# A change to a kernel

A Trainium2 kernel in raw Bass. Each change is traced through the code before it is run; then its result is given, and at the end why.

## The inputs

From the reference program:

~~~python
D_MODEL = 1024
BATCH = 1
SEQ = 1024
DEPTH = 2
N_MIXERS = 2
N_MLA = (DEPTH + 1) // 2
N_LRU = DEPTH // 2
MLA_HEADS = 8
QK_NOPE_DIM = 128
QK_ROPE_DIM = 64
V_HEAD_DIM = 128
Q_LORA_RANK = 384
KV_LORA_RANK = 256
ROPE_THETA = 10000.0
Q_BLOCK = 128
ATTN_SCALE = 1.0 / math.sqrt(QK_NOPE_DIM + QK_ROPE_DIM)
LRU_WIDTH = D_MODEL
LRU_BLOCKS = 8
LRU_BLOCK_SIZE = LRU_WIDTH // LRU_BLOCKS
CONV_WIDTH = 4
LRU_C = 8.0
FFN_HIDDEN = 4 * D_MODEL
NORM_EPS = 1e-6
kernel_name = "hybrid_mla_rglru_sandwich_trunk"
_drawn_inputs = setup_inputs
def setup_inputs(seed: int = 0) -> dict:
    key = jax.random.key(seed)
    ks = jax.random.split(key, 24)
    f32 = jnp.float32
    def nrm(k, shape, fan_in):
        return jax.random.normal(k, shape, f32) * (fan_in ** -0.5)
    def gain(k, shape):
        return 1.0 + 0.05 * jax.random.normal(k, shape, f32)
    x = jax.random.normal(ks[0], (BATCH, SEQ, D_MODEL), f32)
    positions = jnp.broadcast_to(jnp.arange(SEQ, dtype=jnp.int32), (BATCH, SEQ))
    mla_in = Q_LORA_RANK + KV_LORA_RANK + QK_ROPE_DIM
    u = jax.random.uniform(ks[14], (N_LRU, LRU_WIDTH), f32, 0.9, 0.999)
    s0 = u ** (1.0 / LRU_C)
    lam = jnp.log(s0) - jnp.log1p(-s0)
    return {
        "x": x,
        "positions": positions,
        "mix_pre_norm": gain(ks[1], (DEPTH, D_MODEL)),
        "mix_post_norm": gain(ks[2], (DEPTH, D_MODEL)),
        "ffn_pre_norm": gain(ks[3], (DEPTH, D_MODEL)),
        "ffn_post_norm": gain(ks[4], (DEPTH, D_MODEL)),
        "mla_w_in": nrm(ks[5], (N_MLA, D_MODEL, mla_in), D_MODEL),
        "mla_q_norm": gain(ks[6], (N_MLA, Q_LORA_RANK)),
        "mla_kv_norm": gain(ks[7], (N_MLA, KV_LORA_RANK)),
        "mla_w_uq": nrm(ks[8], (N_MLA, Q_LORA_RANK, MLA_HEADS * (QK_NOPE_DIM + QK_ROPE_DIM)), Q_LORA_RANK),
        "mla_w_ukv": nrm(ks[9], (N_MLA, KV_LORA_RANK, MLA_HEADS * (QK_NOPE_DIM + V_HEAD_DIM)), KV_LORA_RANK),
        "mla_w_o": nrm(ks[10], (N_MLA, MLA_HEADS * V_HEAD_DIM, D_MODEL), MLA_HEADS * V_HEAD_DIM),
        "lru_w_in": nrm(ks[11], (N_LRU, D_MODEL, 2 * LRU_WIDTH), D_MODEL),
        "lru_conv_w": nrm(ks[12], (N_LRU, CONV_WIDTH, LRU_WIDTH), CONV_WIDTH),
        "lru_conv_b": 0.01 * jax.random.normal(ks[13], (N_LRU, LRU_WIDTH), f32),
        "lru_w_a": nrm(ks[15], (N_LRU, LRU_BLOCKS, LRU_BLOCK_SIZE, LRU_BLOCK_SIZE), LRU_BLOCK_SIZE),
        "lru_b_a": 0.01 * jax.random.normal(ks[16], (N_LRU, LRU_WIDTH), f32),
        "lru_w_x": nrm(ks[17], (N_LRU, LRU_BLOCKS, LRU_BLOCK_SIZE, LRU_BLOCK_SIZE), LRU_BLOCK_SIZE),
        "lru_b_x": 0.01 * jax.random.normal(ks[18], (N_LRU, LRU_WIDTH), f32),
        "lru_lambda": lam,
        "lru_w_out": nrm(ks[19], (N_LRU, LRU_WIDTH, D_MODEL), LRU_WIDTH),
        "ffn_w_up": nrm(ks[20], (DEPTH, D_MODEL, FFN_HIDDEN), D_MODEL),
        "ffn_w_down": nrm(ks[21], (DEPTH, FFN_HIDDEN, D_MODEL), FFN_HIDDEN),
    }
def setup_inputs(seed=0):
    import zlib
    import numpy as np
    out = dict(_drawn_inputs(seed))
    spreads = {}
    factors = {'lru_conv_b': 4.212, 'lru_b_a': 63.146, 'lru_b_x': 24.706}
    for name, (base, spread) in spreads.items():
        noise = np.random.default_rng([zlib.crc32(name.encode()), seed]).standard_normal(out[name].shape)
        drawn = base * np.exp(spread * noise) if base else spread * noise
        out[name] = __import__('jax').numpy.asarray(drawn.astype(out[name].dtype))
    for name, factor in factors.items():
        out[name] = (out[name] * factor).astype(out[name].dtype)
    return out
~~~

## The kernel

This version passes the check below. Parts that the changes do not touch are left out, as marked.

~~~python
from collections import namedtuple
from contextlib import ExitStack
import numpy as np
import concourse.bass as bass
from concourse import mybir
F32 = mybir.dt.float32
F32R = mybir.dt.float32r
BF16 = mybir.dt.bfloat16
I32 = mybir.dt.int32
ACT = mybir.ActivationFunctionType
ALU = mybir.AluOpType
AX = mybir.AxisListType
P = 128
D = 1024
SEQ = 1024
TB = SEQ // P
KT = D // P
HALF = 512
# ... lines 19 to 22 left out
QK, KK = QRANK // P, KVRANK // P
# ... lines 24 to 31 left out
FFN = 4 * D
FG = 4
MLP_GROUPS = FFN // P // FG
CONV = 4
CH = D // P
# ... lines 37 to 39 left out
KB = 1024
# ... lines 41 to 43 left out
AT_W = AT_RAW + 16 * KB
def inverse_frequencies():
    return (ROPE_THETA ** (-np.arange(0, ROPE, 2) / ROPE)).astype(np.float32)
def trunk(nc, x, positions, inv_freq, gains, qkv_gain, w_in_q, w_in_kv, w_heads, w_rope, w_o,
          w_rec, w_gate, w_ax, lru_vec, w_out, w_up, w_down, out):
    base = (nc.sbuf_base + 31) // 32 * 32
    def at(name, shape, dtype, offset):
        return nc.alloc_sbuf_tensor_at(name, [P, *shape], dtype, offset=base + offset)
    with ExitStack() as ctx:
        def sems(stage, *names):
            return namedtuple(stage, names)(*(ctx.enter_context(nc.semaphore(f"{stage}_{n}")) for n in names))
        xs = [nc.dram_tensor(f"x_after_{n}", (TB, P, D), F32, kind="Internal").ap() for n in range(3)]
        ps = ctx.enter_context(nc.psum_tensor("ps", [P, 8, HALF], F32))
# ... lines 57 to 61 left out
        junk = at("junk", [D], BF16, 2048)
        stat = at("stat", [6, 6, TB], F32, 4096)
# ... lines 64 to 68 left out
        stat1 = at("stat1", [3, 2 * TB], F32, 5856)
        hth = at("hth", [KT, SEQ], F32R, AT_HT)
# ... lines 71 to 77 stand in the diff
        def three_passes(pe, dst, wh, wl, xh, xl, first, last):
            pe.matmul(dst, wh, xh, start=first, stop=False)
            pe.matmul(dst, wh, xl, start=False, stop=False)
# ... lines 81 to 120 stand in the diff
                    act.wait_ge(copies, step + 1)
                    act.activation(rows[:, step, :], psf[:, step % 2 * D:step % 2 * D + D], ACT.Copy).then_inc(E.y_ready, 1)
                act.wait_ge(E.y_ready, post(n, step + 1))
                act.wait_ge(E.ss_x, pre(min(n, 3), max(0, step - 1)) if n < 4 else pre(3, TB))
                act.wait_ge(E.ss_y, post(n, step))
                act.activation(junk[:], rows[:, step, :], ACT.Square,
                               accum_out=stat[:, 0, n, step:step + 1]).then_inc(E.ss_y, 1)
            tb = step - 1
            if 0 <= tb < TB and n < 4:
                if n > 0:
                    act.wait_ge(E.x_new, post(n, tb + 1))
                else:
                    act.wait_ge(*x_loaded(n, tb))
# ... lines 134 to 140 stand in the diff
                act.wait_ge(E.turned, pre(n, tb + 1))
                src = psf[:, 2 * D + tb % 2 * D:3 * D + tb % 2 * D].rearrange("p (f t) -> p f t", f=KT)
                act.activation(hth[:, :, tb * P:(tb + 1) * P], src, ACT.Copy).then_inc(E.ht_hi, 1)
        def end_gpsimd(pool, n, step):
            if step < TB and n > 0:
                col = slice(step, step + 1)
                pool.wait_ge(E.ss_y, post(n, step + 1))
                pool.tensor_scalar(stat[:, 1, n, col], stat[:, 0, n, col], 1.0 / D, NORM_EPS, ALU.mult, ALU.add).then_inc(E.var_y, 1)
                pool.wait_ge(E.var_y, post(n, step + 1))
                pool.tensor_tensor(stat[:, 2, n, col], stat[:, 1, n, col], power[:], ALU.pow).then_inc(E.rstd_y, 1)
# ... lines 151 to 157 stand in the diff
                if n < 4:
                    pool.wait_ge(E.ss_x, pre(n, tb + 1))
                    pool.tensor_scalar(stat[:, 4, n, col], stat[:, 3, n, col], 1.0 / D, NORM_EPS, ALU.mult, ALU.add).then_inc(E.var_x, 1)
                    pool.wait_ge(E.var_x, pre(n, tb + 1))
                    pool.tensor_tensor(stat[:, 5, n, col], stat[:, 4, n, col], power[:], ALU.pow).then_inc(E.rstd_x, 1)
        def end_vector(dve, n, step):
            tb = step - 1
            if 0 <= tb < TB and n > 0:
                if tb == 0:
# ... lines 167 to 173 stand in the diff
                    dve.wait_ge(E.gain_in, gains_loaded(n))
                if n == 0:
                    dve.wait_ge(*x_loaded(n, tb))
# ... lines 177 to 184 stand in the diff
                src = psf[:, 2 * D + tb % 2 * D:3 * D + tb % 2 * D].rearrange("p (f t) -> p f t", f=KT)
                dst = slice(tb * P, (tb + 1) * P)
                dve.tensor_tensor(htl[:, :, dst], src, f32(hth[:, :, dst]), ALU.subtract).then_inc(E.ht_lo, 1)
        def end_tensor(pe, n, tb):
            if not 0 <= tb < TB or n == 4:
                return
            pe.wait_ge(E.hn, pre(n, tb + 1))
            if tb >= 2:
                pe.wait_ge(E.ht_lo, pre(n, tb - 1))
            for f in range(KT):
                col = 2 * D + tb % 2 * D + f * P
# ... lines 196 to 202 stand in the diff
        PROJ = {n: sems(f"proj{n}", "raw_in0", "raw_in1", "raw_in2", "raw_in3", "w_hi", "w_lo", "a_hi", "a_lo", "y_done")
                for n in (1, 3)}
        def proj_loads(sp, n, w, chunks):
            q = PROJ[n]
            for k in chunks:
                if k >= 4:
                    sp.wait_ge(q.w_lo, k - 3)
                sp.dma_start(raw[:, k % 4, :], w[k]).then_inc((q.raw_in0, q.raw_in1, q.raw_in2, q.raw_in3)[k % 4], 16)
# ... lines 211 to 227 left out
        def proj_tensor(pe, n):
            q = PROJ[n]
            for step in range(STEPS):
                if step < TB:
# ... lines 232 to 234 left out
                    for k in range(KT):
# ... lines 236 to 239 left out
                        for c in range(D // HALF):
                            dst = ps[:, tb % 2 * 2 + c, :]
                            cut = slice(c * HALF, (c + 1) * HALF)
                            mm = three_passes(pe, dst, hth[:, k, blk], htl[:, k, blk], wo_h[k][:, cut], wo_l[k][:, cut],
                                              k == 0, k == KT - 1)
                    mm.then_inc(q.y_done, 1)
                end_tensor(pe, n, step - 3)
        u_h = at("u_h", [FG, SEQ], F32R, AT_W)
        u_l = at("u_l", [FG, SEQ], F32R, AT_W + 16 * KB)
        dn_h = at("dn_h", [FG, D], F32R, AT_W + 32 * KB)
        dn_l = at("dn_l", [FG, D], F32R, AT_W + 48 * KB)
        up_h = [at(f"up_h{s}", [KT, P], F32R, AT_W + (72 - 8 * s) * KB) for s in range(2)]
        up_l = [at(f"up_l{s}", [KT, P], F32R, AT_W + (76 - 8 * s) * KB) for s in range(2)]
        relu = at("relu", [2, HALF], F32, AT_W + 80 * KB)
        squared = at("squared", [2, HALF], F32, AT_W + 84 * KB)
        MLP = {n: sems(f"mlp{n}", "raw_in0", "raw_in1", "raw_in2", "raw_in3", "w_hi", "w_lo", "up_done", "relu", "sq",
# ... lines 256 to 268 stand in the diff
            def load(src, row, slot, split_before):
                sp.wait_ge(q.w_lo, split_before)
                sp.dma_start(raw[:, slot, :], src[layer, row]).then_inc(ins[slot], 16)
            def group(g, last):
                rows_ = [sp.snap(g * FG + i) for i in range(2, FG + 2)] if not isinstance(g, int) else [g * FG + i for i in range(2, FG + 2)]
                load(w_up, rows_[0], 0, 8 * g + 1)
                load(w_down, rows_[0], 1, 8 * g + 2)
                load(w_up, rows_[1], 2, 8 * g + 3)
                load(w_down, rows_[1], 3, 8 * g + 4)
# ... lines 278 to 285 left out
        def mlp_chunk(n, g, kind, i):
            slot = SLOT[kind, i % FG]
            early = (kind, i) in (("down", 0), ("down", 1))
# ... lines 289 to 291 left out
            return slot, arrived, dn_h[:, i, :], dn_l[:, i, :]
        def mlp_first_up(n, i):
            return i, 16, up_h[i][:].rearrange("p a b -> p (a b)"), up_l[i][:].rearrange("p a b -> p (a b)")
        def split_hi(act, q, chunk):
            slot, arrived, hi, lo = chunk
            act.wait_ge((q.raw_in0, q.raw_in1, q.raw_in2, q.raw_in3)[slot], arrived)
            act.activation(hi, raw[:, slot, 0:hi.shape[1]], ACT.Copy).then_inc(q.w_hi, 1)
        def split_lo(dve, q, chunk, count):
            slot, arrived, hi, lo = chunk
            dve.wait_ge(q.w_hi, count)
# ... lines 302 to 310 stand in the diff
                    act.activation(relu[:, i % 2, :], ps[:, 4 + i % 4, :], ACT.Relu).then_inc(q.relu, 1)
                    act.wait_ge(q.relu, 8 * g + i + 1)
                    act.activation(u_h[:, ft, half * HALF:(half + 1) * HALF], relu[:, i % 2, :], ACT.Square).then_inc(q.u_hi, 1)
# ... lines 314 to 333 stand in the diff
                group(g, False)
                act.wait_ge(q.down_done, 8 * g + 8)
# ... lines 336 to 344 stand in the diff
                    dve.tensor_tensor(u_l[:, ft, cut], squared[:, i % 2, :], f32(u_h[:, ft, cut]), ALU.subtract).then_inc(q.u_lo, 1)
# ... lines 346 to 368 stand in the diff
                for tb in range(TB):
                    add(g, tb, q.y_sum)
            group(MLP_GROUPS - 1, True)
            dve.wait_ge(q.y_sum, 1 + TB * (MLP_GROUPS - 1))
            for step in range(STEPS):
# ... lines 374 to 381 stand in the diff
            pool.memset(rows[:], 0.0).then_inc(q.y_sum, 1)
            def group(g):
                for i in range(2 * FG):
                    pool.wait_ge(q.relu, 8 * g + i + 1)
                    if i >= 2:
                        pool.wait_ge(q.u_lo, 8 * g + i - 1)
                    pool.tensor_tensor(squared[:, i % 2, :], relu[:, i % 2, :], relu[:, i % 2, :], ALU.mult).then_inc(q.sq, 1)
            with pool.Fori(0, MLP_GROUPS - 1) as g:
                group(g)
# ... lines 391 to 399 stand in the diff
                        pe.wait_ge(q.w_lo, 8 * g + (5 if ft == 2 else 7))
                    if i >= 4:
                        pe.wait_ge(q.relu, 8 * g + i - 3)
                    for k in range(KT):
                        mm = three_passes(pe, ps[:, 4 + i % 4, :], up_h[ft % 2][:, k, :], up_l[ft % 2][:, k, :],
                                          hth[:, k, half * HALF:(half + 1) * HALF], htl[:, k, half * HALF:(half + 1) * HALF],
                                          k == 0, k == KT - 1)
                    mm.then_inc(q.up_done, 1)
# ... lines 408 to 431 stand in the diff
                else:
                    pe.wait_ge(E.y_ready, post(n, tb - 1))
            for step in range(STEPS):
                if step < TB:
                    down(MLP_GROUPS - 1, step, last_bank_free)
                if step == 0:
                    pe.wait_ge(q.relu, 8 * MLP_GROUPS)
                end_tensor(pe, n, step - 3)
        wq_h = at("wq_h", [KT, QRANK], F32R, AT_W)
        wq_l = at("wq_l", [KT, QRANK], F32R, AT_W + 12 * KB)
# ... lines 442 to 601 left out
        def mla_in_tensor(pe):
            def turn(i):
# ... lines 604 to 607 left out
                for f in range(tiles):
                    mm = pe.transpose(ps[:, 2 + i % 2, f * P:(f + 1) * P], latent[:, i % 2, f * P:(f + 1) * P], ident[:])
# ... lines 610 to 719 left out
            def project(g, step, j, i):
                n = aux(step, j, i)
                act.wait_ge(B.projected, NPROJ * g + projections(step, j, i))
                act.activation(part_of(step, j, i)[0], aux_src(n), ACT.Copy).then_inc(B.aux_hi, 1)
# ... lines 724 to 768 left out
        def mla_vector(dve):
            def project(g, step, j, i):
                n = aux(step, j, i)
                m = proj_order.index((step, j, i))
                hi, lo = part_of(step, j, i)
                dve.wait_ge(B.aux_hi, len(proj_order) * g + m + 1)
                dve.tensor_tensor(lo, aux_src(n), f32(hi), ALU.subtract).then_inc(B.aux_free, 1)
# ... lines 776 to 786 left out
            with dve.Fori(0, GROUPS) as g:
# ... lines 788 to 818 left out
                for j in range(GH):
                    pending = None
                    for step, i in head_steps(j):
# ... lines 822 to 837 left out
                        elif step == "turn":
# ... lines 839 to 841 left out
                            half, kb, q0 = key_block(i)
# ... lines 843 to 853 left out
        def mla_tensor(pe):
# ... lines 855 to 857 left out
            def project(g, step, j, i):
                n = aux(step, j, i)
                bank_wait(g, n)
                hh, hl = hw_h[j % 2], hw_l[j % 2]
                pe.wait_ge(B.hw_lo, GH * g + j + 1)
                cut = slice(i * HALF, (i + 1) * HALF)
                if step == "q":
                    for k in range(QK):
                        w = slice(k * P, (k + 1) * P)
                        mm = three_passes(pe, aux_src(n), hh[:, w], hl[:, w], cq_h[:, k, cut], cq_l[:, k, cut], k == 0, k == QK - 1)
                elif step == "k":
                    for k in range(KK):
                        w = slice((QK + k) * P, (QK + k + 1) * P)
                        mm = three_passes(pe, aux_src(n), hh[:, w], hl[:, w], ckv_h[:, k, cut], ckv_l[:, k, cut], k == 0, k == KK - 1)
                else:
                    for t in range(4):
                        blk = slice((4 * i + t) * P, (4 * i + t + 1) * P)
                        for k in range(KK):
                            w = slice((QK + KK + k) * P, (QK + KK + k + 1) * P)
                            mm = three_passes(pe, aux_src(n)[:, t * P:(t + 1) * P], ckv_h[:, k, blk], ckv_l[:, k, blk],
                                              hh[:, w], hl[:, w], k == 0, k == KK - 1)
                mm.then_inc(B.projected, 1)
            pe.wait_ge(A.lo, 2 * TB)
            pe.wait_ge(A.k_lo, 2)
            with pe.Fori(0, GROUPS) as g:
                pe.wait_ge(B.rw_lo, g + 1)
                def rope_product(t):
                    bank_wait(g, t)
                    for b in range(2):
                        blk = slice((2 * t + b) * P, (2 * t + b + 1) * P)
                        for k in range(QK):
                            mm = three_passes(pe, aux_src(t)[:, b * 256:(b + 1) * 256], cq_h[:, k, blk], cq_l[:, k, blk],
# ... lines 890 to 892 left out
                for t in range(4):
# ... lines 894 to 896 left out
                    for b in range(2):
# ... lines 898 to 900 left out
                        for h in range(GH):
                            mm = pe.transpose(ps[:, 4 + n % 2, h * P:(h + 1) * P], qsplit[:, b, h].rearrange("p a b -> p (a b)"), ident[:])
# ... lines 903 to 906 left out
                for j in range(GH):
                    qh, ql, kh, kl = qn_h[j % 2], qn_l[j % 2], kn_h[j % 2], kn_l[j % 2]
                    pe.wait_ge(B.aux_free, AUX * g + aux("k", j, 1) + 1)
                    for step, i in head_steps(j):
                        if step in "qkv":
                            project(g, step, j + 1, i)
                        elif step == "scores":
# ... lines 914 to 917 left out
                            for c in range(i // 4 + 1):
# ... lines 919 to 923 left out
                                mm = pe.matmul(dst, qrot[:, j, blk], krot_l[:, keys], start=False, stop=c < i // 4)
                            mm = pe.matmul(ps[:, i % 2 * 2 + c, width - P:width], identr[:], maskr[:], start=False, stop=True)
                            mm.then_inc(B.scores, 1)
                        elif step == "turn":
                            half, kb, q0 = key_block(i)
# ... lines 929 to 931 left out
                            for q in range(q0 // P, 4):
                                mm = pe.transpose(ps[:, 4 + n % 2, q * P:(q + 1) * P], probs[:, q, kb * P:(kb + 1) * P], ident[:])
                            mm.then_inc(B.turned, 1)
                        else:
                            half, kb, q0 = key_block(i)
                            m = 12 * j + i
                            n = aux("out", j, half)
# ... lines 939 to 942 left out
                            mm = three_passes(pe, aux_src(n)[:, q0:HALF], v_h[:, kb, :], v_l[:, kb, :], pt_h[:, m % 2, q0:HALF],
                                              pt_l[:, m % 2, q0:HALF], kb == 0, i in (3, 11))
                            mm.then_inc(B.pv, 1)
# ... lines 946 to 953 stand in the diff
        xc_l = at("xc_l", [SEQ], F32R, AT_W + 14 * KB)
        PAD = CONV - 1
        rec = at("rec", [SEQ + 8], F32, AT_W + 18 * KB)
        o = AT_W + 23 * KB
        xc = at("xc", [SEQ], F32, o)
        gate = at("gate", [SEQ], F32, o + 4 * KB)
# ... lines 960 to 967 left out
        vec = at("vec", [CH, VEC], F32, 6304)
        tilev = at("tilev", [VEC], F32, 6624)
        dtmp = at("dtmp", [5, CH], F32, 6688)
        V_CONV_B, V_B_A, V_B_X, V_LAM, V_DECAY, V_DECAY2 = range(CONV, VEC)
# ... lines 972 to 981 stand in the diff
                sp.wait_ge(L.w_lo, 3 * n + 1)
                sp.dma_start(raw[:, 0, :], w_rec[row]).then_inc(L.raw_in0, 16)
                sp.wait_ge(L.w_lo, 3 * n + 2)
                sp.dma_start(raw[:, 1, :], w_gate[row]).then_inc(L.raw_in1, 16)
                sp.wait_ge(L.w_lo, 3 * n + 3)
                sp.dma_start(raw[:, 2, 0:2 * P], w_ax[row]).then_inc(L.raw_in2, 16)
        LRU_WEIGHTS = {"rec": (0, rec_h, rec_l), "gate": (1, gw_h, gw_l), "ax": (2, ax_h, ax_l)}
        def lru_split_hi(act, n, which):
            slot, hi, lo = LRU_WEIGHTS[which]
            act.wait_ge((L.raw_in0, L.raw_in1, L.raw_in2)[slot], 16 * n + 16)
            act.activation(flat(hi), raw[:, slot, 0:flat(hi).shape[1]], ACT.Copy).then_inc(L.w_hi, 1)
        def lru_split_lo(dve, n, which):
            slot, hi, lo = LRU_WEIGHTS[which]
            dve.wait_ge(L.w_hi, 3 * n + slot + 1)
            dve.tensor_tensor(flat(lo), raw[:, slot, 0:flat(hi).shape[1]], f32(flat(hi)), ALU.subtract).then_inc(L.w_lo, 1)
        BANKS_REC, BANKS_GATE, BANKS_R, BANKS_I = 0, 2, 4, 6
        def pair(b):
            return psf[:, b * HALF:b * HALF + D]
        def tile_vec(k):
            return tilev[:, k:k + 1]
        def lru_scalar(act):
            act.wait_ge(L.vec_in, 16)
# ... lines 1004 to 1010 stand in the diff
                act.activation(rec[:, PAD:PAD + SEQ], pair(BANKS_REC), ACT.Copy).then_inc(L.rec_copied, 1)
                if not last:
                    lru_split_hi(act, n + 1, "rec")
                act.wait_ge(L.conv, CONV * n + CONV)
                act.activation(xc_h[:], xc[:], ACT.Copy).then_inc(L.xc_hi, 1)
                act.wait_ge(L.gate_done, n + 1)
                act.activation(gate[:], pair(BANKS_GATE), ACT.Gelu_apprx_tanh).then_inc(L.gated, 1)
                if not last:
                    lru_split_hi(act, n + 1, "gate")
                act.wait_ge(L.ax_done, n + 1)
                act.activation(rgate[:], pair(BANKS_R), ACT.Sigmoid, bias=tile_vec(V_B_A)).then_inc(L.sigmoid, 1)
                act.activation(igate[:], pair(BANKS_I), ACT.Sigmoid, bias=tile_vec(V_B_X)).then_inc(L.sigmoid, 1)
                act.wait_ge(L.sigmoid, 2 * n + 1)
                act.activation(tanh[:], rgate[:], ACT.Tanh, scale=tile_vec(V_DECAY)).then_inc(L.tanh, 1)
                act.activation(winv[:], rgate[:], ACT.Exp, scale=tile_vec(V_DECAY2)).then_inc(L.estimate, 1)
                act.wait_ge(L.tanh, n + 1)
                act.activation(root[:], tanh[:], ACT.Sqrt, scale=4.0).then_inc(L.root, 1)
                if not last:
                    lru_split_hi(act, n + 1, "ax")
# ... lines 1030 to 1032 left out
        def lru_setup_vector(dve):
# ... lines 1034 to 1046 left out
            for k in range(15, 1, -2):
                after(dve.scalar_tensor_tensor(out=p, in0=p, scalar=1.0 / k, in1=s2, op0=ALU.add, op1=ALU.mult))
            after(dve.scalar_tensor_tensor(out=p, in0=p, scalar=1.0, in1=s, op0=ALU.add, op1=ALU.mult))
            after(dve.tensor_scalar(s, vec[:, :, V_LAM], -1.0, 0.0, ALU.mult, ALU.max))
            after(dve.scalar_tensor_tensor(out=p, in0=p, scalar=2.0, in1=s, op0=ALU.mult, op1=ALU.add))
            after(dve.tensor_scalar(vec[:, :, V_DECAY], p, LRU_C / 2, None, ALU.mult))
            after(dve.tensor_scalar(vec[:, :, V_DECAY2], p, -LRU_C, None, ALU.mult))
# ... lines 1054 to 1060 stand in the diff
                dve.tensor_copy(tilev[:], vec_flat[:, bass.ds(n * VEC, VEC)] if not last else vec_flat[:, n * VEC:(n + 1) * VEC]).then_inc(L.tile_vec, 1)
                dve.wait_ge(L.tile_vec, n + 1)
                dve.wait_ge(L.rec_copied, n + 1)
                dve.tensor_scalar(xc[:], rec[:, PAD:PAD + SEQ], tile_vec(CONV - 1), tile_vec(V_CONV_B), ALU.mult, ALU.add).then_inc(L.conv, 1)
                for k in range(CONV - 1):
                    dve.wait_ge(L.conv, CONV * n + k + 1)
                    dve.scalar_tensor_tensor(out=xc[:], in0=rec[:, k:k + SEQ], scalar=tile_vec(k), in1=xc[:], op0=ALU.mult,
                                             op1=ALU.add).then_inc(L.conv, 1)
# ... lines 1069 to 1099 left out
        def lru_gpsimd(pool):
            pool.wait_ge(MLP[2].down_done, TB * MLP_GROUPS)
            pool.memset(rec[:, 0:PAD], 0.0).then_inc(L.padded, 1)
            def tile(n):
                pool.wait_ge(L.sigmoid, 2 * n + 2)
                pool.tensor_tensor(igate[:], igate[:], xc[:], ALU.mult).then_inc(L.ix, 1)
                pool.wait_ge(L.u, n + 1)
                pool.wait_ge(L.ix, n + 1)
                pool.tensor_tensor(bgate[:], bgate[:], igate[:], ALU.mult).then_inc(L.b, 1)
# ... lines 1109 to 1126 stand in the diff
                    for half in range(2):
# ... lines 1128 to 1136 stand in the diff
        def _(sp):
# ... lines 1138 to 1169 stand in the diff
            end_loads(sp, 4)
            end_sync(sp, 4)
        @block.scalar
        def _(act):
# ... lines 1174 to 1181 left out
            mla_in_scalar(act)
            mla_scalar(act)
# ... lines 1184 to 1202 stand in the diff
        @block.vector
        def _(dve):
# ... lines 1205 to 1209 left out
            mla_in_vector(dve)
            mla_vector(dve)
# ... lines 1212 to 1227 stand in the diff
            pool.memset(mask[:], 0.0).then_inc(C.zeroed, 1)
            pool.memset(power[:], -0.5).then_inc(C.power, 1)
# ... lines 1230 to 1262 left out
def packed(inputs):
# ... lines 1264 to 1275 left out
    ax = np.stack([f("lru_w_a")[0], f("lru_w_x")[0]], axis=2).reshape(CH, P, 2 * P)
    vec = np.concatenate([f("lru_conv_w")[0], f("lru_conv_b"), f("lru_b_a"), f("lru_b_x"), f("lru_lambda")])
    gains = np.stack([f(k)[layer] for layer in range(2)
                      for k in ("mix_pre_norm", "mix_post_norm", "ffn_pre_norm", "ffn_post_norm")])
    up = f("ffn_w_up").reshape(2, KT, P, FFN // P, P).transpose(0, 3, 2, 1, 4).reshape(2, FFN // P, P, KT * P)
# ... lines 1281 to 1309 left out
~~~

## The check

Each version is built for the chip and then run in the instruction-level simulator with its race detector on. The run must end, and the outputs must be finite and agree with the reference within bounds. A version can fail by a data race, a semaphore race, a deadlock, NaN or inf, wrong values, a read of memory that it has not written, or a refusal by the build. The simulator fills memory that was never written with NaN and refuses most reads of bytes that still belong to an earlier tile.

## Change 1, to the kernel above

~~~diff
--- before.py
+++ after.py
@@ -71,7 +71,8 @@
         htl = at("htl", [KT, SEQ], F32R, AT_HT + 32 * KB)
         raw = at("raw", [4, D], F32, AT_RAW)
         rows = at("rows", [TB, D], F32, AT_S)
-        gain = at("gain", [2, D], F32, AT_W + 64 * KB)
+        gain0 = at("gain0", [D], F32, AT_W + 64 * KB)
+        GAIN = 2
         xt = at("xt", [2, D], F32, AT_W + 80 * KB)
         def f32(ap):
             return ap.bitcast(F32)
@@ -81,40 +82,49 @@
             return pe.matmul(dst, wl, xh, start=False, stop=last)
         E = sems("end", "x_in0", "x_in1", "gain_in", "y_ready", "ss_y", "var_y", "rstd_y", "scaled", "x_new", "ss_x", "var_x",
                  "rstd_x", "hn", "turned", "ht_hi", "ht_lo", "x_out0", "x_out1")
+        X_IN = sems("input", *(f"block{tb}" for tb in range(TB)))
         def pre(n, k):
             return TB * n + k
         def post(n, k):
             return TB * (n - 1) + k
         def x_loaded(n, tb):
-            return (E.x_in0, E.x_in1)[tb % 2], 16 * (TB // 2 * n + tb // 2 + 1)
+            if n == 0:
+                return X_IN[tb], 16
+            return (E.x_in0, E.x_in1)[tb % 2], 16 * (TB // 2 * (n - 1) + tb // 2 + 1)
         def x_stored(n, tb):
             return (E.x_out0, E.x_out1)[tb % 2], 16 * (TB // 2 * (n - 1) + tb // 2 + 1)
+        def x_block(n, tb):
+            return rows[:, tb, :] if n == 0 else xt[:, tb % 2, :]
         def gains_loaded(n):
             return 16 * (2 * n + 1 if n < 4 else 2 * n)
         x_src = [x, x, *xs]
         x_dst = [None, *xs, out]
         def end_loads(sp, n):
-            if n > 0:
-                sp.dma_start(gain[:, 0, :], gains[2 * n - 1:2 * n, :].partition_broadcast(P)).then_inc(E.gain_in, 16)
+            if n == 0:
+                sp.dma_start(rows[:, 0, :], x_src[0][0]).then_inc(x_loaded(0, 0)[0], 16)
+                sp.dma_start(gain0[:], gains[0:1, :].partition_broadcast(P)).then_inc(E.gain_in, 16)
+                for tb in range(1, TB):
+                    sp.dma_start(rows[:, tb, :], x_src[0][tb]).then_inc(x_loaded(0, tb)[0], 16)
+                return
+            sp.dma_start(raw[:, GAIN, :], gains[2 * n - 1:2 * n, :].partition_broadcast(P)).then_inc(E.gain_in, 16)
             if n < 4:
-                sp.dma_start(gain[:, 1, :], gains[2 * n:2 * n + 1, :].partition_broadcast(P)).then_inc(E.gain_in, 16)
+                sp.dma_start(raw[:, GAIN + 1, :], gains[2 * n:2 * n + 1, :].partition_broadcast(P)).then_inc(E.gain_in, 16)
             sp.dma_start(xt[:, 0, :], x_src[n][0]).then_inc(E.x_in0, 16)
             sp.dma_start(xt[:, 1, :], x_src[n][1]).then_inc(E.x_in1, 16)
         def end_sync(sp, n):
             for tb in range(TB):
-                x_in, x_out = (E.x_in0, E.x_out0) if tb % 2 == 0 else (E.x_in1, E.x_out1)
-                if n > 0:
-                    sp.wait_ge(E.x_new, post(n, tb + 1))
-                    sp.dma_start(x_dst[n][tb], xt[:, tb % 2, :]).then_inc(x_out, 16)
+                sp.wait_ge(E.x_new, post(n, tb + 1))
+                sp.dma_start(x_dst[n][tb], xt[:, tb % 2, :]).then_inc(x_stored(n, tb)[0], 16)
                 if tb + 2 < TB:
-                    if n > 0:
-                        sp.wait_ge(*x_stored(n, tb))
+                    sp.wait_ge(*x_stored(n, tb))
                     if n < 4:
                         sp.wait_ge(E.hn, pre(n, tb + 1))
-                    sp.dma_start(xt[:, tb % 2, :], x_src[n][tb + 2]).then_inc(x_in, 16)
-            if n > 0:
-                sp.wait_ge(*x_stored(n, TB - 2))
-                sp.wait_ge(*x_stored(n, TB - 1))
+                    sp.dma_start(xt[:, tb % 2, :], x_src[n][tb + 2]).then_inc(x_loaded(n, tb + 2)[0], 16)
+            sp.wait_ge(*x_stored(n, TB - 2))
+            sp.wait_ge(*x_stored(n, TB - 1))
+            if n < 4:
+                sp.wait_ge(E.hn, pre(n, TB))
+        DVE_SUMS = 6
         def end_scalar(act, n, step, copies):
             if step < TB and n > 0:
                 if copies:
@@ -134,7 +144,7 @@
                 act.wait_ge(E.ss_x, pre(n, tb))
                 if n > 0:
                     act.wait_ge(E.ss_y, post(n, min(step + 1, TB)))
-                act.activation(junk[:], xt[:, tb % 2, :], ACT.Square,
+                act.activation(junk[:], x_block(n, tb), ACT.Square,
                                accum_out=stat[:, 3, n, tb:tb + 1]).then_inc(E.ss_x, 1)
             tb = step - 3
             if 0 <= tb < TB and n < 4:
@@ -151,7 +161,7 @@
             tb = step - 1
             if 0 <= tb < TB:
                 col = slice(tb, tb + 1)
-                if n > 0:
+                if 0 < n and tb < DVE_SUMS:
                     pool.wait_ge(*x_loaded(n, tb))
                     pool.wait_ge(E.scaled, post(n, tb + 1))
                     pool.tensor_tensor(xt[:, tb % 2, :], xt[:, tb % 2, :], rows[:, tb, :], ALU.add).then_inc(E.x_new, 1)
@@ -167,7 +177,12 @@
                     dve.wait_ge(E.gain_in, gains_loaded(n))
                 dve.wait_ge(E.rstd_y, post(n, tb + 1))
                 dve.scalar_tensor_tensor(out=rows[:, tb, :], in0=rows[:, tb, :], scalar=stat[:, 2, n, tb:tb + 1],
-                                         in1=gain[:, 0, :], op0=ALU.mult, op1=ALU.mult).then_inc(E.scaled, 1)
+                                         in1=raw[:, GAIN, :], op0=ALU.mult, op1=ALU.mult).then_inc(E.scaled, 1)
+                if tb >= DVE_SUMS:
+                    dve.wait_ge(*x_loaded(n, tb))
+                    dve.wait_ge(E.scaled, post(n, tb + 1))
+                    dve.wait_ge(E.x_new, post(n, tb))
+                    dve.tensor_tensor(xt[:, tb % 2, :], xt[:, tb % 2, :], rows[:, tb, :], ALU.add).then_inc(E.x_new, 1)
             tb = step - 2
             if 0 <= tb < TB and n < 4:
                 if n == 0 and tb == 0:
@@ -177,8 +192,8 @@
                 else:
                     dve.wait_ge(E.x_new, post(n, tb + 1))
                 dve.wait_ge(E.rstd_x, pre(n, tb + 1))
-                dve.scalar_tensor_tensor(out=rows[:, tb, :], in0=xt[:, tb % 2, :], scalar=stat[:, 5, n, tb:tb + 1],
-                                         in1=gain[:, 1, :], op0=ALU.mult, op1=ALU.mult).then_inc(E.hn, 1)
+                dve.scalar_tensor_tensor(out=rows[:, tb, :], in0=x_block(n, tb), scalar=stat[:, 5, n, tb:tb + 1],
+                                         in1=gain0[:] if n == 0 else raw[:, GAIN + 1, :], op0=ALU.mult, op1=ALU.mult).then_inc(E.hn, 1)
             tb = step - 3
             if 0 <= tb < TB and n < 4:
                 dve.wait_ge(E.ht_hi, pre(n, tb + 1))
@@ -196,7 +211,7 @@
                 mm = pe.transpose(psf[:, col:col + P], rows[:, tb, f * P:(f + 1) * P], ident[:])
             mm.then_inc(E.turned, 1)
         STEPS = TB + 3
-        EARLY = 6
+        EARLY = (5, 7)
         aT = at("aT", [KT * SEQ], F32, AT_S)
         wo_h = [at(f"wo_h{k}", [D], F32R, AT_W + 8 * KB * k) for k in range(KT)]
         wo_l = [at(f"wo_l{k}", [D], F32R, AT_W + 8 * KB * k + 4 * KB) for k in range(KT)]
@@ -256,13 +271,16 @@
                        "u_hi", "u_lo", "down_done", "y_sum") for n in (2, 4)}
         SLOT = {("up", 0): 0, ("up", 1): 1, ("down", 0): 2, ("down", 1): 3,
                 ("up", 2): 0, ("down", 2): 1, ("up", 3): 2, ("down", 3): 3}
-        def mlp_loads_first(sp, n, layer):
+        def mlp_loads_first(sp, n, layer, kinds):
             q = MLP[n]
-            sp.dma_start(raw[:, 0, :], w_up[layer, 0]).then_inc(q.raw_in0, 16)
-            sp.dma_start(raw[:, 1, :], w_up[layer, 1]).then_inc(q.raw_in1, 16)
-            sp.dma_start(raw[:, 2, :], w_down[layer, 0]).then_inc(q.raw_in2, 16)
-            sp.dma_start(raw[:, 3, :], w_down[layer, 1]).then_inc(q.raw_in3, 16)
+            if "up" in kinds:
+                sp.dma_start(raw[:, 0, :], w_up[layer, 0]).then_inc(q.raw_in0, 16)
+                sp.dma_start(raw[:, 1, :], w_up[layer, 1]).then_inc(q.raw_in1, 16)
+            if "down" in kinds:
+                sp.dma_start(raw[:, 2, :], w_down[layer, 0]).then_inc(q.raw_in2, 16)
+                sp.dma_start(raw[:, 3, :], w_down[layer, 1]).then_inc(q.raw_in3, 16)
         SPLITS = [("down", 0), ("down", 1), ("up", 2), ("down", 2), ("up", 3), ("down", 3), ("up", 4), ("up", 5)]
+        UP_ORDER = [(0, 0), (1, 0), (0, 1), (1, 1), (2, 0), (2, 1), (3, 0), (3, 1)]
         def mlp_sync(sp, n, layer):
             q = MLP[n]
             ins = (q.raw_in0, q.raw_in1, q.raw_in2, q.raw_in3)
@@ -302,9 +320,9 @@
             dve.tensor_tensor(lo, raw[:, slot, 0:hi.shape[1]], f32(hi), ALU.subtract).then_inc(q.w_lo, 1)
         def mlp_scalar(act, n):
             q = MLP[n]
-            def evacuate(g, ft):
-                for half in range(2):
-                    i = 2 * ft + half
+            def evacuate(g, *numbers):
+                for i in numbers:
+                    ft, half = UP_ORDER[i]
                     act.wait_ge(q.up_done, 8 * g + i + 1)
                     if i >= 2:
                         act.wait_ge(q.sq, 8 * g + i - 1)
@@ -314,20 +332,18 @@
             def group(g, last):
                 split_hi(act, q, mlp_chunk(n, g, *SPLITS[0]))
                 split_hi(act, q, mlp_chunk(n, g, *SPLITS[1]))
-                evacuate(g, 0)
+                evacuate(g, 0, 1, 2)
                 split_hi(act, q, mlp_chunk(n, g, *SPLITS[2]))
                 split_hi(act, q, mlp_chunk(n, g, *SPLITS[3]))
-                evacuate(g, 1)
+                evacuate(g, 3)
                 split_hi(act, q, mlp_chunk(n, g, *SPLITS[4]))
                 split_hi(act, q, mlp_chunk(n, g, *SPLITS[5]))
-                evacuate(g, 2)
+                evacuate(g, 4, 5)
                 if not last:
                     split_hi(act, q, mlp_chunk(n, g, *SPLITS[6]))
-                evacuate(g, 3)
+                evacuate(g, 6, 7)
                 if not last:
                     split_hi(act, q, mlp_chunk(n, g, *SPLITS[7]))
-            act.wait_ge(E.hn, pre(n - 1, TB))
-            split_hi(act, q, mlp_first_up(n, 1))
             act.wait_ge(*x_stored(n - 1, TB - 2))
             act.wait_ge(*x_stored(n - 1, TB - 1))
             with act.Fori(0, MLP_GROUPS - 1) as g:
@@ -336,9 +352,9 @@
             group(MLP_GROUPS - 1, True)
         def mlp_vector(dve, n, early):
             q = MLP[n]
-            def evacuate(g, ft):
-                for half in range(2):
-                    i = 2 * ft + half
+            def evacuate(g, *numbers):
+                for i in numbers:
+                    ft, half = UP_ORDER[i]
                     cut = slice(half * HALF, (half + 1) * HALF)
                     dve.wait_ge(q.sq, 8 * g + i + 1)
                     dve.wait_ge(q.u_hi, 8 * g + i + 1)
@@ -346,23 +362,22 @@
             def group(g, last):
                 split_lo(dve, q, mlp_chunk(n, g, *SPLITS[0]), 8 * g + 3)
                 split_lo(dve, q, mlp_chunk(n, g, *SPLITS[1]), 8 * g + 4)
-                evacuate(g, 0)
+                evacuate(g, 0, 1, 2)
                 split_lo(dve, q, mlp_chunk(n, g, *SPLITS[2]), 8 * g + 5)
                 split_lo(dve, q, mlp_chunk(n, g, *SPLITS[3]), 8 * g + 6)
-                evacuate(g, 1)
+                evacuate(g, 3)
                 split_lo(dve, q, mlp_chunk(n, g, *SPLITS[4]), 8 * g + 7)
                 split_lo(dve, q, mlp_chunk(n, g, *SPLITS[5]), 8 * g + 8)
-                evacuate(g, 2)
+                evacuate(g, 4, 5)
                 if not last:
                     split_lo(dve, q, mlp_chunk(n, g, *SPLITS[6]), 8 * g + 9)
-                evacuate(g, 3)
+                evacuate(g, 6, 7)
                 if not last:
                     split_lo(dve, q, mlp_chunk(n, g, *SPLITS[7]), 8 * g + 10)
             def add(g, tb, signal):
                 dve.wait_ge(q.down_done, 8 * g + tb + 1)
                 ins = dve.tensor_tensor(rows[:, tb, :], psf[:, tb % 2 * D:tb % 2 * D + D], rows[:, tb, :], ALU.add)
                 ins.then_inc(signal, 1)
-            split_lo(dve, q, mlp_first_up(n, 1), 2)
             dve.wait_ge(q.y_sum, 1)
             with dve.Fori(0, MLP_GROUPS - 1) as g:
                 group(g, False)
@@ -374,8 +389,8 @@
                 if step < TB:
                     add(MLP_GROUPS - 1, step, E.y_ready)
                 end_vector(dve, n, step)
-                if step == EARLY:
-                    early()
+                if step in EARLY:
+                    early(EARLY.index(step))
         def mlp_gpsimd(pool, n):
             q = MLP[n]
             pool.wait_ge(E.turned, pre(n - 1, TB))
@@ -391,9 +406,10 @@
             group(MLP_GROUPS - 1)
         def mlp_tensor(pe, n):
             q = MLP[n]
-            def up(g, order):
-                for ft, half in order:
-                    i = 2 * ft + half
+            def up(g):
+                for i, (ft, half) in enumerate(UP_ORDER):
+                    if i in (0, 2):
+                        pe.wait_ge(E.ht_lo, pre(n - 1, TB // 2 * (half + 1)))
                     if ft < 2:
                         pe.wait_ge(q.w_lo, 8 * g + 1 + ft if isinstance(g, int) and g == 0 else 8 * g + ft + 1)
                     else:
@@ -408,24 +424,23 @@
             def down(g, tb, bank_free):
                 blk = slice(tb * P, (tb + 1) * P)
                 if tb == 0:
-                    pe.wait_ge(q.u_lo, 8 * g + 8)
                     pe.wait_ge(q.w_lo, 8 * g + 8)
                 bank_free(tb)
                 for ft in range(FG):
+                    if tb == 0:
+                        pe.wait_ge(q.u_lo, 8 * g + UP_ORDER.index((ft, 1)) + 1)
                     for c in range(D // HALF):
                         cut = slice(c * HALF, (c + 1) * HALF)
                         mm = three_passes(pe, ps[:, tb % 2 * 2 + c, :], u_h[:, ft, blk], u_l[:, ft, blk],
                                           dn_h[:, ft, cut], dn_l[:, ft, cut], ft == 0, ft == FG - 1)
                 mm.then_inc(q.down_done, 1)
-            order = [(ft, half) for ft in range(FG) for half in range(2)]
-            pe.wait_ge(E.ht_lo, pre(n - 1, TB))
             with pe.Fori(0, MLP_GROUPS - 1) as g:
-                up(g, order)
+                up(g)
                 def bank_free(tb):
                     pe.wait_ge(q.y_sum, 8 * g + tb if tb >= 2 else 8 * g + 1)
                 for tb in range(TB):
                     down(g, tb, bank_free)
-            up(MLP_GROUPS - 1, order)
+            up(MLP_GROUPS - 1)
             def last_bank_free(tb):
                 if tb < 2:
                     pe.wait_ge(q.y_sum, 1 + TB * (MLP_GROUPS - 1))
@@ -946,8 +961,8 @@
                 pe.wait_ge(B.aux_free, AUX * g + AUX)
         rec_h = at("rec_h", [KT, P], F32R, AT_W + 72 * KB)
         rec_l = at("rec_l", [KT, P], F32R, AT_W + 76 * KB)
-        gw_h = at("gw_h", [KT, P], F32R, AT_W)
-        gw_l = at("gw_l", [KT, P], F32R, AT_W + 4 * KB)
+        gw_h = at("gw_h", [KT, P], F32R, AT_W + 64 * KB)
+        gw_l = at("gw_l", [KT, P], F32R, AT_W + 68 * KB)
         ax_h = at("ax_h", [2, P], F32R, AT_W + 8 * KB)
         ax_l = at("ax_l", [2, P], F32R, AT_W + 9 * KB)
         xc_h = at("xc_h", [SEQ], F32R, AT_W + 10 * KB)
@@ -972,10 +987,13 @@
         L = sems("lru", "vec_in", "raw_in0", "raw_in1", "raw_in2", "w_hi", "w_lo", "setup", "padded", "tile_vec", "rec_done", "gate_done",
                  "ax_done", "rec_copied", "gated", "conv", "xc_hi", "xc_lo", "sigmoid", "tanh", "estimate", "root", "inv", "decay", "u",
                  "ix", "b", "scan", "out")
-        def lru_loads_first(sp):
-            sp.dma_start(raw[:, 0, :], w_rec[0]).then_inc(L.raw_in0, 16)
-            sp.dma_start(raw[:, 1, :], w_gate[0]).then_inc(L.raw_in1, 16)
-            sp.dma_start(raw[:, 2, 0:2 * P], w_ax[0]).then_inc(L.raw_in2, 16)
+        def lru_loads_first(sp, kinds):
+            if "rec" in kinds:
+                sp.dma_start(raw[:, 0, :], w_rec[0]).then_inc(L.raw_in0, 16)
+            if "gate" in kinds:
+                sp.dma_start(raw[:, 1, :], w_gate[0]).then_inc(L.raw_in1, 16)
+            if "ax" in kinds:
+                sp.dma_start(raw[:, 2, 0:2 * P], w_ax[0]).then_inc(L.raw_in2, 16)
         def lru_sync(sp):
             with sp.Fori(0, CH - 1) as n:
                 row = sp.snap(n + 1)
@@ -1004,7 +1022,6 @@
             act.activation(dtmp[:, 0, :], vec[:, :, V_LAM], ACT.Abs).then_inc(L.setup, 1)
             act.wait_ge(L.setup, 1)
             act.activation(dtmp[:, 1, :], dtmp[:, 0, :], ACT.Exp, scale=-1.0).then_inc(L.setup, 1)
-            lru_split_hi(act, 0, "gate")
             lru_split_hi(act, 0, "ax")
             def tile(n, last):
                 act.wait_ge(L.rec_done, n + 1)
@@ -1054,7 +1071,6 @@
         vec_flat = vec[:].rearrange("p a b -> p (a b)")
         def lru_vector(dve):
             lru_setup_vector(dve)
-            lru_split_lo(dve, 0, "gate")
             lru_split_lo(dve, 0, "ax")
             dve.wait_ge(L.padded, 1)
             def tile(n, last):
@@ -1109,18 +1125,18 @@
             with pool.Fori(0, CH) as n:
                 tile(n)
         def lru_tensor(pe):
-            def project(n, which, banks, done):
+            def project(n, which, halves):
                 slot, wh, wl = LRU_WEIGHTS[which]
+                banks, done = ((BANKS_REC, L.rec_done), (BANKS_GATE, L.gate_done))[slot]
                 pe.wait_ge(L.w_lo, 3 * n + slot + 1)
-                for half in range(2):
+                for half in halves:
                     cut = slice(half * HALF, (half + 1) * HALF)
                     for k in range(KT):
                         mm = three_passes(pe, ps[:, banks + half, :], wh[:, k, :], wl[:, k, :], hth[:, k, cut], htl[:, k, cut],
                                           k == 0, k == KT - 1)
-                mm.then_inc(done, 1)
-            def tile(n):
-                project(n, "rec", BANKS_REC, L.rec_done)
-                project(n, "gate", BANKS_GATE, L.gate_done)
+                if 1 in halves:
+                    mm.then_inc(done, 1)
+            def gates(n):
                 pe.wait_ge(L.w_lo, 3 * n + 3)
                 pe.wait_ge(L.xc_lo, n + 1)
                 for g, banks in ((0, BANKS_R), (1, BANKS_I)):
@@ -1128,9 +1144,17 @@
                         cut = slice(half * HALF, (half + 1) * HALF)
                         mm = three_passes(pe, ps[:, banks + half, :], ax_h[:, g, :], ax_l[:, g, :], xc_h[:, cut], xc_l[:, cut], True, True)
                 mm.then_inc(L.ax_done, 1)
+            pe.wait_ge(E.ht_lo, pre(2, TB // 2))
+            project(0, "rec", (0,))
+            project(0, "gate", (0,))
             pe.wait_ge(E.ht_lo, pre(2, TB))
-            with pe.Fori(0, CH) as n:
-                tile(n)
+            project(0, "rec", (1,))
+            project(0, "gate", (1,))
+            gates(0)
+            with pe.Fori(1, CH) as n:
+                project(n, "rec", (0, 1))
+                project(n, "gate", (0, 1))
+                gates(n)
         C = sems("const", "zeroed", "ident", "mask", "power", "rounded")
         block = ctx.enter_context(nc.Block())
         @block.sync
@@ -1138,32 +1162,34 @@
             end_loads(sp, 0)
             mla_in_small(sp)
             mla_in_loads(sp, range(4))
-            end_sync(sp, 0)
             mla_in_loads(sp, range(4, 6))
             sp.dma_start(vec[:, :, 0:VEC_IN], lru_vec).then_inc(L.vec_in, 16)
             mla_loads(sp)
             sp.wait_ge(B.hw_lo, HEADS)
             sp.wait_ge(B.pv, PVS * GROUPS)
             proj_loads(sp, 1, w_o, range(2))
-            end_loads(sp, 1)
             proj_loads(sp, 1, w_o, range(2, KT))
             sp.wait_ge(PROJ[1].w_lo, KT)
-            mlp_loads_first(sp, 2, 0)
+            end_loads(sp, 1)
+            mlp_loads_first(sp, 2, 0, ("up",))
             end_sync(sp, 1)
+            mlp_loads_first(sp, 2, 0, ("down",))
             mlp_sync(sp, 2, 0)
             sp.wait_ge(MLP[2].w_lo, 8 * MLP_GROUPS)
             sp.wait_ge(MLP[2].u_lo, 8 * MLP_GROUPS)
             end_loads(sp, 2)
-            lru_loads_first(sp)
+            lru_loads_first(sp, ("rec", "gate"))
             end_sync(sp, 2)
+            lru_loads_first(sp, ("ax",))
             lru_sync(sp)
             sp.wait_ge(L.w_lo, 3 * CH)
             proj_loads(sp, 3, w_out, range(4))
-            end_loads(sp, 3)
             proj_loads(sp, 3, w_out, range(4, KT))
             sp.wait_ge(PROJ[3].w_lo, KT)
-            mlp_loads_first(sp, 4, 1)
+            end_loads(sp, 3)
+            mlp_loads_first(sp, 4, 1, ("up",))
             end_sync(sp, 3)
+            mlp_loads_first(sp, 4, 1, ("down",))
             mlp_sync(sp, 4, 1)
             sp.wait_ge(MLP[4].w_lo, 8 * MLP_GROUPS)
             sp.wait_ge(MLP[4].u_lo, 8 * MLP_GROUPS)
@@ -1184,19 +1210,19 @@
             proj_scalar(act, 1, B.pv, PVS * GROUPS, B.aux_free, AUX * GROUPS)
             for step in range(STEPS):
                 end_scalar(act, 1, step, PROJ[1].y_done)
-                if step == EARLY:
-                    split_hi(act, MLP[2], mlp_first_up(2, 0))
+                if step in EARLY:
+                    split_hi(act, MLP[2], mlp_first_up(2, EARLY.index(step)))
             mlp_scalar(act, 2)
             for step in range(STEPS):
                 end_scalar(act, 2, step, None)
-                if step == EARLY:
-                    lru_split_hi(act, 0, "rec")
+                if step in EARLY:
+                    lru_split_hi(act, 0, ("rec", "gate")[EARLY.index(step)])
             lru_scalar(act)
             proj_scalar(act, 3, L.out, CH, L.out, CH)
             for step in range(STEPS):
                 end_scalar(act, 3, step, PROJ[3].y_done)
-                if step == EARLY:
-                    split_hi(act, MLP[4], mlp_first_up(4, 0))
+                if step in EARLY:
+                    split_hi(act, MLP[4], mlp_first_up(4, EARLY.index(step)))
             mlp_scalar(act, 4)
             for step in range(STEPS):
                 end_scalar(act, 4, step, None)
@@ -1212,16 +1238,16 @@
             proj_vector(dve, 1)
             for step in range(STEPS):
                 end_vector(dve, 1, step)
-                if step == EARLY:
-                    split_lo(dve, MLP[2], mlp_first_up(2, 0), 1)
-            mlp_vector(dve, 2, lambda: lru_split_lo(dve, 0, "rec"))
+                if step in EARLY:
+                    split_lo(dve, MLP[2], mlp_first_up(2, EARLY.index(step)), EARLY.index(step) + 1)
+            mlp_vector(dve, 2, lambda i: lru_split_lo(dve, 0, ("rec", "gate")[i]))
             lru_vector(dve)
             proj_vector(dve, 3)
             for step in range(STEPS):
                 end_vector(dve, 3, step)
-                if step == EARLY:
-                    split_lo(dve, MLP[4], mlp_first_up(4, 0), 1)
-            mlp_vector(dve, 4, lambda: None)
+                if step in EARLY:
+                    split_lo(dve, MLP[4], mlp_first_up(4, EARLY.index(step)), EARLY.index(step) + 1)
+            mlp_vector(dve, 4, lambda i: None)
         @block.gpsimd
         def _(pool):
             pool.memset(ident[:], 0.0).then_inc(C.zeroed, 1)
~~~

### Trace

1. Hunks in order.
- Gains: `gain` becomes `gain0` (AT_W+64 KB) plus raw slots 2 and 3.
- Stage 0 input goes straight to `rows`, on eight `X_IN` semaphores; `x_loaded`, `end_loads` and `end_sync` are renumbered.
- `end_scalar` reads `x_block`.
- The residual adds of tb 6 and 7 move from Pool to DVE; hn reads new operands.
- `EARLY` becomes (5, 7).
- `mlp_loads_first` is split in two. `UP_ORDER` renumbers the up products in act, dve and pe. The E.hn wait and the late up-1 split go.
- PE `up` waits for `ht_lo` by halves; `down` waits for `u_lo` per ft.
- `gw_h`/`gw_l` move to AT_W+64 and +68 KB; LRU loads are split; the gate split is early.
- `lru_tensor` peels tile 0 and projects by halves.
- Sync, scalar and vector programs are reordered to match.

2. Gain counts. Stage 0 gives 16. Stages 1 to 3 give 32 each, and stage 4 gives 16. `gains_loaded`: n=0 16, n=1 48, n=3 112, n=4 128. The sums are 16, 48, 112 and 128. Each wait asks for the full total, so partial DMA increments cannot satisfy it. The counts agree.

3. x counts. For n≥1, each of x_in0/x_in1 gets one load in `end_loads` and three in `end_sync`, four per stage. For n=1, tb=0, the wait is 16; for tb=6 it is 64; for n=2, tb=0, it is 80. Only one load per semaphore is in flight, because a reload follows `x_stored`, which follows x_new. Stage 0 has one semaphore per block, written before `x_block` is read.

4. Stage 0 in place: does hn overwrite `rows[:, tb, :]` before ACT's Square reads it? hn waits `rstd_x`, which Pool makes after `ss_x`. Ordered.

5. Raw slots 2 and 3 as gains. In stage 1, `sp.wait_ge(PROJ[1].w_lo, KT)` precedes the gain loads, so all w_o chunks have been split. The down loads into slots 2 and 3 follow `end_sync(sp, 1)`, which ends with `E.hn >= 16`, the last gain read. Stage 2: MLP[2].w_lo counts 2 + 7·8 + 6 = 64, which is waited for. Then `ax` goes to slot 2 after hn >= 24. Stage 3 repeats stage 1. No overlap.

6. x_new now has two incrementing engines. DVE at tb=6 waits x_new post(n,6), Pool's sixth. At tb=7 it waits its own seventh. Pool's first in the next stage waits E.scaled post(n+1,1), issued after DVE waited for the eighth in hn. The increments are totally ordered. For deadlock: DVE's tb=7 add at step 8 needs load 7, hence hn of tb 5, issued at step 7. It moves.

7. Early up-1 split. up_h1/up_l1 occupy 64 to 72 KB. wo ends at 64 KB, and the gains of stages 1 to 4 no longer sit there. The w_lo order is still up0=1, up1=2, down0=3, as `split_lo` counts expect. With the E.hn wait gone from `mlp_scalar`, is ACT's relu write onto xt safe? ACT's own step 10 waited `E.turned` pre(n,8), which PE gave after hn 8, and both stores are waited for. Closed.

8. gw_h at 64 KB over up_h1: ACT splits the gate at step 7 of stage 2, after y_ready for step 7, hence after last-group down products, which follow all up products on PE, whose matmuls complete in program order. Whether lines 960 to 967 place an LRU buffer past 64 KB is left out.

9. UP_ORDER numbering. PE makes product i in bank 4+i%4; ACT and DVE use the same index. `down` tb=0 waits for u_lo of (ft,1): ft=0 index 2, so 3; ft=1 gives 4; ft=2 gives 6; ft=3 gives 8. The half-0 tiles come earlier in DVE order. In evacuation, i=4 needs the w_lo 5 split (up 2), made before it on both engines. Consistent.

10. PE entry to `up`. The old line `pe.wait_ge(E.ht_lo, pre(n - 1, TB))` stood before the first group. Now `if i in (0, 2): pe.wait_ge(E.ht_lo, pre(n - 1, TB // 2 * (half + 1)))`. For n=2, i=0, half=0, this is pre(1,4) = 12; for i=2, half=1, it is 16. For SBUF this covers hth/htl columns 0 to 511, blocks 0 to 3. The removed wait also guarded PSUM, so banks need a trace.

11. Banks. `end_tensor` writes `col = 2 * D + tb % 2 * D + f * P`. Even tb starts at float 2048, and 2048/512 is bank 4, so even tb uses banks 4 and 5, odd tb 6 and 7. `up` i=0 writes `ps[:, 4 + i % 4, :]`, bank 4; i=1 writes bank 5. Who last reads banks 4 and 5? Block tb=6: ACT's hth copy, then DVE's `tensor_tensor(htl..., src, ...)`, which increments ht_lo to pre(1,7) = 15.

12. What PE has waited for at i=0 of group 0:
- end_tensor tb=6: ht_lo >= pre(1,5) = 13.
- end_tensor tb=7: hn >= 16 and ht_lo >= pre(1,6) = 14.
- i=0: ht_lo >= 12, already met, and q.w_lo >= 1, given by DVE at step 5.
- i=1: q.w_lo >= 2, given at step 7. The relu wait begins at i=4.
Nothing asks for 15. Does hn=16 imply it? In `end_vector` step 9, hn of tb 7 comes first and the htl subtraction of tb 6 second. So hn=16 fires before the DVE read of banks 4 and 5 starts.

13. So after hn=16, PE runs eight transposes for tb 7 and then writes bank 4 with start set, while DVE may still be reading the same bank for tb 6. ACT's tb=6 copy is unordered in the same way, since only ht_hi would show it. The Trainium skill's PSUM page says a TensorE write and a VectorE or ScalarE access in one bank and quadrant together raise a collision, and that software must guard by bank. Values from tb 6 could be lost too. The i=2 wait for 16 comes after two products have been written.

14. The LRU start has a shorter wait too, but its first products use banks 0 and 2. Those hold down sums that DVE read before hn of tb 7. For gate and rec, w_lo comes from steps 5 and 7. No similar fault there. Stage 4 repeats step 12 with n=4.

15. Weighing. Loads, gain slots, split counts and x_new close. The open place, repeated in MLP[4], is the first two up products of MLP[2] into banks 4 and 5, unordered with the block 6 evacuation by DVE and ACT. The missing order holds on every schedule, and a race detector should report it before any value comparison. The forecast is a data race.

Verdict before the run: it fails with a data race (chance of passing: 5 in 100).

### Result

The version failed with a data race.

~~~text
PsumBankConflict: PSUM bank conflict (core 0): PE WRITE(ps) and the earlier Activation READ(ps) both use PSUM bank 4, partitions 0-31, and nothing orders them: the earlier instruction is Activation instruction #335 and engine PE is only synchronized with Activation instructions through #334.
Prior Instruction I-1506 : ACT Activation wait:S[end_turned]>=15 out=[dt.float32r@hth_61_set+768:[[8192, 128], [1024, 8], [1, 128]]] in=[dt.float32@ps_set+2048:[[4096, 128], [1, 1024]], 0, 1, 0] func=ActivationFunctionType.Copy  update:S[end_ht_hi]++1
Current Instruction I-6971 :  PE Matmult wait:S[mlp2_w_lo]>=R[PE_tmp_6968] out=[dt.float32@ps_set+2048:[[4096, 128], [1, 512]]] in=[dt.float32r@hth_61_set:[[8192, 128], [1, 512]], dt.float32r@up_h0_88_set:[[1024, 128], [1, 128]]] start_tensor_calc=True stop_tensor_calc=False tile_size=(128, 128) tile_position=(0, 0) 
~~~

## Trying a fix

Steps 11 to 13 found it. `S[end_turned]>=15` is pre(1, 7), block 6, so I-1506 is its hth copy from banks 4 and 5; I-6971 is `up` product 0 of MLP[2], into bank 4. `E.ht_lo` >= 15 is missing. MLP[4] repeats this.

~~~diff
--- before.py
+++ after.py
@@ -410,5 +410,5 @@
                 for i, (ft, half) in enumerate(UP_ORDER):
                     if i in (0, 2):
-                        pe.wait_ge(E.ht_lo, pre(n - 1, TB // 2 * (half + 1)))
+                        pe.wait_ge(E.ht_lo, pre(n - 1, TB - 1 + half))
                     if ft < 2:
                         pe.wait_ge(q.w_lo, 8 * g + 1 + ft if isinstance(g, int) and g == 0 else 8 * g + ft + 1)
~~~

Product 0 now waits for 15, so block 6's copy and subtraction have left banks 4 and 5; the copy is covered because DVE waits for `ht_hi`. Product 2 keeps 16 for banks 6 and 7. MLP[4] gets the same order. Neither count needs a later PE product, so no deadlock arises. The LRU start uses banks 0 and 2, already free. Left-out buffer placements, such as those near `gw_h`, remain the main risk. Chance of passing: 87 in 100.

The patched version passed the check.

The pass confirms that asking for 15 before product 0 and 16 before product 2 is enough in the simulator; the patched version was not run on a chip. It cures the fault for MLP[2] and MLP[4] with one line. It gives up only the overlap of products 0 and 1 with block 6's evacuation, and still lets them start before block 7's ends. The forecast's worry about left-out placements did not come true.

## Why change 1 failed

The deciding rule comes from the message and the Trainium skill's PSUM page: two engines may not access one bank and quadrant at once, whichever columns of data the matmul reads. Before the change, `pe.wait_ge(E.ht_lo, pre(n - 1, TB))` stood ahead of the first group and protected every bank. The page says the chip raises an error and readers mostly get wrong data, so an overlap would harm a run (not run).

The trace in hindsight. The forecast was right. Steps 11 and 12 decided it, and both hold. Step 13 is false in "only ht_hi would show it": DVE waits for `ht_hi` 15 before the block 6 subtraction, so `ht_lo` 15 shows ACT's copy as well, and the repair relies on that. The message names the ACT read, which step 13 placed second after the DVE read. Step 8 left the LRU buffers of the left-out lines open; the patched version's pass shows no conflict there in the simulator. The repeat in stage 4 that step 14 names is cured by the same line.

To carry over. When a wait is relaxed to the data columns that a matmul reads, also trace which PSUM banks it writes, and check that the remaining waits cover the last access, read or write, of every other engine to each bank in the quadrants that the matmul writes.
